# Transformer stack with gated mixing, stick-breaking, sparse and memory attention blocks

A Trainium2 kernel in raw Bass, and a series of changes to it. Each change is traced through the code, then its result is given.

The kernel runs a stack of gated mixing, feed-forward, attention and memory layers over 256 tokens of width 1024. SP streams the weights as numbered units through `raw`; ScalarE copies each unit into `w_hi`, VectorE forms the remainder in `w_lo`, and TensorE takes three products per pair of high and low parts. Column and row products gather in the four `acc` banks, while transposes and scores pass through the four `tb` banks, which are numbered in one running sequence. Pool builds masks, loads gains and computes the reciprocal square roots. Counting semaphores order everything: `s_hi`, `s_lo` and `s_used` for weight units, `s_turned` and `s_tfree` for `tb` banks, `s_read` for `acc` blocks, and `s_dch` through `link` inside VectorE.

## The inputs

The reference program's inputs, by name, type and shape:

~~~text
x: float32 [1, 256, 1024]
a_norm: float32 [1, 1024]
a_w_in: float32 [1, 1024, 4096]
a_sgu_norm: float32 [1, 2048]
a_w_spatial: float32 [1, 8, 128, 128]
a_b_spatial: float32 [1, 8, 128]
a_w_out: float32 [1, 2048, 1024]
kv_norm: float32 [1024]
w_kv: float32 [1024, 2048]
b_norm: float32 [1, 1024]
b_w_q: float32 [1, 1024, 1024]
b_rel_bias: float32 [1, 16, 513]
b_w_o: float32 [1, 1024, 1024]
ffn_norm: float32 [2, 1024]
ffn_w_gate_up: float32 [2, 1024, 5632]
ffn_w_down: float32 [2, 2816, 1024]
final_norm: float32 [1024]
mem_2: float32 [1, 256, 1024]
positions_2: int32 [1, 256]
ffn1_norm_2: float32 [1, 1024]
ffn1_wg_2: float32 [1, 1024, 2816]
ffn1_wu_2: float32 [1, 1024, 2816]
ffn1_wd_2: float32 [1, 2816, 1024]
mix_norm_2: float32 [1, 1024]
w_in_2: float32 [1, 1024, 2840]
nsa_q_norm_2: float32 [1, 64]
nsa_kc_norm_2: float32 [1, 64]
nsa_ks_norm_2: float32 [1, 64]
nsa_kw_norm_2: float32 [1, 64]
cmp_pos_k_2: float32 [1, 32, 64]
cmp_w1_k_2: float32 [1, 2048, 256]
cmp_w2_k_2: float32 [1, 256, 64]
cmp_pos_v_2: float32 [1, 32, 64]
cmp_w1_v_2: float32 [1, 2048, 256]
cmp_w2_v_2: float32 [1, 256, 64]
w_out_2: float32 [1, 1024, 1024]
mem_x_norm_2: float32 [1, 1024]
mem_kv_norm_2: float32 [1, 1024]
mem_wq_2: float32 [1, 1024, 256]
mem_wk_2: float32 [1, 1024, 256]
mem_wv_2: float32 [1, 1024, 256]
mem_q_norm_2: float32 [1, 64]
mem_k_norm_2: float32 [1, 64]
mem_wo_2: float32 [1, 256, 1024]
ffn2_norm_2: float32 [1, 1024]
ffn2_wg_2: float32 [1, 1024, 2816]
ffn2_wu_2: float32 [1, 1024, 2816]
ffn2_wd_2: float32 [1, 2816, 1024]
~~~

## The kernel

This version passes the check below. Parts that the changes do not touch are left out, as marked.

~~~python
from contextlib import ExitStack
import numpy as np
import concourse.bass as bass
from concourse import mybir
P = 128
F32 = mybir.dt.float32
F32R = mybir.dt.float32r
I32 = mybir.dt.int32
ALU = mybir.AluOpType
ACT = mybir.ActivationFunctionType
AX_X = mybir.AxisListType.X
TOK = 256
TT = TOK // P
D = 1024
KD = D // P
HEAD = 64
SCALE = HEAD ** -0.5
EPS = 1e-6
NEG = -1e30
A_DFF = 2048
A_GROUPS = 8
FFN = 2816
FFN_BLK = 256
FFN_NB = FFN // FFN_BLK
FFN_KT = FFN // P
B_HEADS = 16
IN_COLS = 2840
MIX_HEADS = 8
MEM_HEADS = 4
N_CMP = 15
CMP_HID = 256
ROT = 16
THETA = 500000.0
MEM_AT = 5
UNIT = 2048
RING = 4
RAW = 3
BLK = 512
(G_A, G_FFN0, G_KV, G_B, G_FFN1, G_MEMKV, G_FINAL, G_FFN2, G_MIX, G_MEMX, G_FFN3) = range(11)
GAINS = [("a_norm", 0), ("ffn_norm", 0), ("kv_norm", 0), ("b_norm", 0), ("ffn_norm", D), ("mem_kv_norm_2", 0),
         ("final_norm", 0), ("ffn1_norm_2", 0), ("mix_norm_2", 0), ("mem_x_norm_2", 0), ("ffn2_norm_2", 0)]
(R_A, R_FFN0, R_KV, R_FFN1, R_MEM, R_FINAL, R_FFN2, R_MIX, R_MEMX, R_FFN3) = range(10)
R_GATE = 15
SQUARES = ([(r, t) for r in range(5) for t in range(2)] + [(5, 0), (6, 0), (5, 1), (6, 1)]
           + [(r, t) for r in range(7, 10) for t in range(2)])
RSQRTS = SQUARES[:2] + [(R_GATE, 0)] + SQUARES[2:]
Z_Q, Z_KC, Z_VC, Z_KS, Z_VS, Z_KW, Z_VW, Z_G, Z_SQ, Z_SK, Z_SV = (
    0, 512, 640, 768, 896, 1024, 1152, 1280, 1304, 1816, 2328)
TWO_PI = 2.0 * np.pi
PI_A = 6.28125
PI_B = float(np.float32(np.round((TWO_PI - PI_A) * 2.0 ** 20) / 2.0 ** 20))
PI_C = float(TWO_PI - PI_A - PI_B)
ROUND = 1.5 * 2.0 ** 23
PI_MAX = 3.1415925
def build(nc, ins, out):
    units = []
    def part(w, r0, kt, c0, n):
        return w[r0:r0 + kt * P, c0:c0 + n].rearrange("(k p) n -> p k n", p=P)
    def by_columns(w, n_cols, start=0):
        first = len(units)
        for c0 in list(range(start, n_cols, BLK)) + list(range(0, start, BLK)):
            n = min(BLK, n_cols - c0)
            for k0 in range(0, KD, 4):
                units.append((4, n, [(0, part(w, k0 * P, 4, c0, n))]))
        return first
    def by_rows(w, rows):
        first = len(units)
        for k0 in range(0, rows // P, 2):
            units.append((2, D, [(0, part(w, k0 * P, 2, 0, D))]))
        return first
    def gate_up(wg, wu, u_off):
        first = len(units)
        for b in range(FFN_NB):
            for k0 in range(0, KD, 4):
                units.append((4, BLK, [(0, part(wg, k0 * P, 4, b * FFN_BLK, FFN_BLK)),
                                       (FFN_BLK, part(wu, k0 * P, 4, u_off + b * FFN_BLK, FFN_BLK))]))
        return first
    def narrow(w):
        units.append((8, 256, [(0, part(w, 0, 8, 0, 256))]))
        return len(units) - 1
    def ffn_units(wg, wu, u_off, wd):
        g = gate_up(wg, wu, u_off)
        return g, by_rows(wd, FFN)
    U_WIN = by_columns(ins["a_w_in"], 2 * A_DFF, A_DFF)
    U_WOUT = by_rows(ins["a_w_out"], A_DFF)
    U_FFN = [ffn_units(ins["ffn_w_gate_up"][0], ins["ffn_w_gate_up"][0], FFN, ins["ffn_w_down"][0])]
    U_KV = by_columns(ins["w_kv"], 2 * D)
    U_Q = by_columns(ins["b_w_q"], D)
    U_O = by_rows(ins["b_w_o"], D)
    U_FFN.append(ffn_units(ins["ffn_w_gate_up"][1], ins["ffn_w_gate_up"][1], FFN, ins["ffn_w_down"][1]))
    U_FFN.append(ffn_units(ins["ffn1_wg_2"], ins["ffn1_wu_2"], 0, ins["ffn1_wd_2"]))
    U_MIN = by_columns(ins["w_in_2"], IN_COLS)
    U_CMP = len(units)
# ... lines 94 to 96 left out
    U_MKV = narrow(ins["mem_wk_2"])
    narrow(ins["mem_wv_2"])
    U_MOUT = by_rows(ins["w_out_2"], D)
    U_MQ = narrow(ins["mem_wq_2"])
    U_MEMO = by_rows(ins["mem_wo_2"], MEM_HEADS * HEAD)
    U_FFN.append(ffn_units(ins["ffn2_wg_2"], ins["ffn2_wu_2"], 0, ins["ffn2_wd_2"]))
    N_UNITS = len(units)
# ... lines 104 to 111 left out
    def blocks(k):
        c_at[0] += k
        return c_at[0] - k
    def banks(k):
        n_at[0] += k
        return n_at[0] - k
    def splits(k):
        m_at[0] += k
        return banks(k), m_at[0] - k
    def ffn_numbers(with_memory=False):
        tr = splits(4)
        c = blocks(FFN_NB)
        t, between = [], []
        for b in range(FFN_NB):
            if with_memory and b in (MEM_AT, MEM_AT + 1):
                n, m = splits(2)
                between.append((n - 2 * len(between), m - 2 * len(between)))
            t.append(splits(1))
        return dict(norm=tr, c=c, tr=t, cd=blocks(2), mem=between)
    def attention_order(n, ahead=1):
        order = [("S", i) for i in range(ahead)]
        for i in range(n):
            if i + ahead < n:
                order.append(("S", i + ahead))
            order.append(("P", i))
        return order
    def banks_list(n):
        return list(range(banks(n), n_at[0]))
    T_NORM_A = splits(4)
    C_WIN = blocks(8)
    MIX_ORDER = []
# ... lines 143 to 147 left out
    N_MIX = banks(16)
    M_MIX = m_at[0]
    m_at[0] += 8
    C_WOUT = blocks(2)
    F = [ffn_numbers()]
    T_KV = splits(4)
    T_Q = splits(4)
    C_KV = blocks(4)
    N_KT = banks(4)
    C_Q = blocks(2)
    N_QT = banks(4)
    N_ATT1 = banks_list(24)
    K_ATT1 = 0
    T_O = splits(4)
    C_O = blocks(2)
    F.append(ffn_numbers(True))
    T_MEM = F[1]["mem"]
    F.append(ffn_numbers())
    T_MIX2 = splits(4)
    C_MIN = blocks(6)
    N_CSEL = banks(1)
    N_CHID = banks(1)
    N_STQ = banks(4)
    N_HEADS = banks(3)
    N_CHT = banks(1)
    C_MKV = blocks(1)
    N_SB = banks_list(2)
    N_CKV = banks(2)
    N_SB += banks_list(2)
    N_CKT = banks(1)
    N_SB += banks_list(2)
    N_CS = banks(2)
    N_SB += banks_list(2)
    N_CP = banks(1)
    N_SB += banks_list(2)
    N_CO = banks(2)
    N_SB += banks_list(2)
    N_SW = banks_list(24)
    K_SW = 12
    T_MO = splits(4)
    C_MO = blocks(2)
    T_MX = splits(4)
    C_MQ = blocks(1)
    N_MQT = banks(2)
    N_MATT = banks_list(8)
    K_MATT = 24
    T_MEMO = splits(1)
    C_MEMO = blocks(2)
    F.append(ffn_numbers())
    with ExitStack() as ctx:
        def sb(name, shape, dt=F32, where=ctx):
            return where.enter_context(nc.sbuf_tensor(name, shape, dt))
        def sem(name):
            return ctx.enter_context(nc.semaphore(name))
        acc = [ctx.enter_context(nc.psum_tensor(f"acc{i}", [P, BLK], F32)) for i in range(4)]
        tb = [ctx.enter_context(nc.psum_tensor(f"turn{i}", [P, BLK], F32)) for i in range(4)]
        raw = sb("raw", [P, RAW, UNIT])
        w_hi = sb("w_hi", [P, RING, UNIT], F32R)
        w_lo = sb("w_lo", [P, RING, UNIT], F32R)
        xt = [sb("xt0", [P, 2, KD, TOK], F32R)]
        with ExitStack() as s:
            xt.append(sb("xt1", [P, 2, KD, TOK], F32R, where=s))
        with ExitStack() as s:
            mqk = sb("mqk", [P, TT, 8, HEAD], where=s)
            mval = sb("mval", [P, TT, 256], where=s)
            msq = sb("msq", [P, TT, 8, HEAD], where=s)
            mqt = sb("mqt", [P, 4, TOK], where=s)
        sb("under_xt1", [P, 2 * KD * TOK])
        X = sb("X", [P, TT, D])
        xn = sb("xn", [P, TT, D])
        ident = sb("ident", [P, P])
        gain_rows = sb("gain_rows", [P, 2, D])
        causal = sb("causal", [P, TOK])
        later = sb("later", [P, TOK])
        earlier = sb("earlier", [P, TOK])
        cmp_add = sb("cmp_add", [P, TT, 16])
        cmp_keep = sb("cmp_keep", [P, TT, 16])
# ... lines 225 to 283 left out
            nm2 = sb("nm2", [P, 12, 4], where=s)
            sum2 = sb("sum2", [P, 2, TT, 8], where=s)
            rs2 = sb("rs2", [P, 2, TT, 8], where=s)
            with ExitStack() as s2:
                cmp_hl = [sb(f"cmp_{x}", [P, 2, 16, 32], F32R, where=s2) for x in ("high", "low")]
            pt2 = sb("pt2", [P, 2, BLK], where=s)
            vbd = sb("vbd", [P, 8, HEAD], where=s)
            hidg = sb("hidg", [32, 2, CMP_HID], where=s)
        with ExitStack() as s:
            mss = sb("mss", [P, 16], where=s)
            mrs = sb("mrs", [P, 16], where=s)
            sc3 = sb("sc3", [P, 2, BLK], where=s)
            pt3 = sb("pt3", [P, 2, BLK], where=s)
            mx3 = sb("mx3", [P, 4, 4], where=s)
            nm3 = sb("nm3", [P, 4, 4], where=s)
            sum3 = sb("sum3", [P, TT, 4], where=s)
            rs3 = sb("rs3", [P, TT, 4], where=s)
        nr = work[:, 0:1536].rearrange("p (t h d) -> p t h d", t=TT, d=HEAD)
        cmp_a = work[:, 1536:2048].rearrange("p (c g i) -> p c g i", c=2, g=2)
        cmp_g = work[:, 2048:3072].rearrange("p (c l n) -> p c l n", c=2, l=16)
# ... lines 304 to 348 left out
        s_cg = sem("cmp_inputs")
        s_chi = sem("cmp_high")
        s_clo = sem("cmp_low")
        s_chid = sem("cmp_hidden")
        s_ckn = sem("cmp_key_normed")
        s_cmx = sem("cmp_shifted")
        s_cexp = sem("cmp_exp")
        s_cp = sem("cmp_probs")
        s_sig = sem("sigmoids")
        s_a = sem("stick_weights")
        s_sbpv = sem("stick_pv")
        s_sbo = sem("stick_out")
        s_mq = sem("mem_q_ready")
        s_dch = sem("vector_chain")
        s_pch = sem("pool_chain")
        s_out = sem("stored")
        def xt_hl(buf):
            return lambda hl, k: xt[buf][:, hl, k, :]
        def uvt(hl, k):
            return xt[k // KD][:, hl, k % KD, :]
        def ht_hl(hl, k):
            return ht[:, hl, k, :]
        def norms_at(g):
            return g if g <= G_FINAL else g - 1
        def xt_rows(buf, hl, t, q):
            return xt[buf][:, hl, 4 * q:4 * q + 4, t * P:(t + 1) * P]
        def pair(src, hl, k):
            first = src(hl, k)
            return bass.AP(first.tensor, first.offset, [list(first.ap[0]), [1, BLK]])
        def rev(ap, n):
            return bass.AP(ap.tensor, ap.offset + n - 1, [list(x) for x in ap.ap[:-1]] + [[-1, n]])
        def spread(ap, dims):
            return bass.AP(ap.tensor, ap.offset, [list(ap.ap[0])] + dims)
        def items_of(tiles, causal_tiles=True, which=0):
            found = []
            for t in range(TT):
                nk = P * (t + 1) if causal_tiles else TOK
                nh = BLK // nk
                for half in range(2):
                    for j0 in range(0, tiles, nh):
                        found.append((t, half, nk, list(range(j0, j0 + nh)), which))
            return found
        ITEMS1 = items_of(8)
        ITEMS2 = items_of(4)
        ITEMS_SW = ITEMS2 + items_of(4, which=1)
# ... lines 394 to 396 left out
        def _(sp):
            for t in range(TT):
                sp.dma_start(X[:, t, :], ins["x"][0, t * P:(t + 1) * P, :]).then_inc(s_x[t], 16)
            for u, (kt, n, parts) in enumerate(units):
                if u >= RAW:
                    sp.wait_ge(s_lo, u - RAW + 1)
                slot = raw[:, u % RAW, 0:kt * n].rearrange("p (k n) -> p k n", k=kt)
                for c0, src in parts:
# ... lines 405 to 414 left out
        def _(pool):
            chain = [0]
            def link(i):
                chain[0] += 1
                i.then_inc(s_pch, 1)
                pool.wait_ge(s_pch, chain[0])
            def across(src, n):
                return bass.AP(src.tensor, src.offset, [[0, P], [1, n]])
            def load_gain(g):
                if g >= 2:
                    used = g - 2
                    if used == G_FINAL:
                        pool.wait_ge(s_xs, 2)
                    else:
                        pool.wait_ge(s_xn, 2 * norms_at(used) + 2)
                name, first = GAINS[g]
                src = bass.AP(ins[name].tensor, first, [[0, P], [1, D]])
                pool.dma_start(gain_rows[:, g % 2, :], src).then_inc(s_gain[g % 2], 16)
            load_gain(G_A)
            loads = [
# ... lines 435 to 439 left out
            nc.gpsimd.affine_select(out=ident[:], in_=ident[:], compare_op=ALU.not_equal, fill=1.0, base=0,
                                    pattern=[[-1, P]], channel_multiplier=1).then_inc(s_built, 1)
            pool.wait_ge(s_built, 1)
            nc.gpsimd.memset(halfpow[:], -0.5).then_inc(s_built, 1)
            pool.wait_ge(s_built, 2)
            finished = {}
            def rsqrt_of(dst, src, n, width, ready, value, done):
                pool.wait_ge(ready, value)
                link(nc.gpsimd.tensor_scalar(src, src, 1.0 / width, EPS, ALU.mult, ALU.add))
                nc.gpsimd.tensor_tensor(dst, src, halfpow[0:src.shape[0], 0:n], ALU.pow).then_inc(done, 1)
                finished[done] = finished.get(done, 0) + 1
                pool.wait_ge(done, finished[done])
            rows_at = [0]
            def row_rsqrts(n):
                for _ in range(n):
                    r, t = RSQRTS[rows_at[0]]
                    rows_at[0] += 1
                    if r == R_GATE:
                        rsqrt_of(rstd[:, r, :], ss[:, r, :], TT, A_DFF, s_vstat, 1, s_rstd)
                    else:
                        rsqrt_of(rstd[:, r, t:t + 1], ss[:, r, t:t + 1], 1, D, s_stat, SQUARES.index((r, t)) + 1, s_rstd)
            row_rsqrts(2)
            for dst, src in loads:
                pool.dma_start(dst, src).then_inc(s_const, 16)
            load_gain(G_FFN0)
            pool.wait_ge(s_const, 48)
            nc.gpsimd.memset(w_sp[HEAD:P, :, 0:HEAD], 0.0).then_inc(s_built, 1)
            pool.wait_ge(s_built, 3)
            link(nc.gpsimd.memset(causal[:], 0.0))
            link(nc.gpsimd.affine_select(out=causal[:], in_=causal[:], compare_op=ALU.is_ge, fill=NEG, base=P,
# ... lines 470 to 484 left out
            nc.gpsimd.affine_select(out=heads_of[:], in_=heads_of[:], compare_op=ALU.is_ge, fill=0.0, base=15,
                                    pattern=[[16, 8]], channel_multiplier=-1).then_inc(s_built, 1)
            pool.wait_ge(s_built, 4)
            row_rsqrts(3)
            load_gain(G_KV)
            row_rsqrts(2)
            load_gain(G_B)
            pool.wait_ge(s_read, F[0]["cd"] + 2)
            table = ins["b_rel_bias"]
            pool.dma_start(rel[:], bass.AP(table.tensor, 2 * TOK + 1 - 384, [[1, P], [2 * TOK + 1, B_HEADS], [1, TOK]])
                           ).then_inc(s_stage, 16)
            pool.wait_ge(s_stage, 16)
            nc.gpsimd.memset(rel[0:HEAD, :, 0:HEAD], NEG).then_inc(s_rel, 1)
            pool.wait_ge(s_rel, 1)
            load_gain(G_FFN1)
            row_rsqrts(2)
            load_gain(G_MEMKV)
            pool.wait_ge(s_tfree, F[1]["norm"][0] + 4)
            pool.dma_start(xn[:], ins["mem_2"][0].rearrange("(t p) d -> p t d", p=P)).then_inc(s_meml, 16)
            for i, name in enumerate(("mem_q_norm_2", "mem_k_norm_2")):
                pool.dma_start(mgain[:, i], across(ins[name], HEAD)).then_inc(s_meml, 16)
            row_rsqrts(2)
            load_gain(G_FINAL)
# ... lines 508 to 511 left out
            load_gain(G_MEMX)
            pool.wait_ge(s_read, F[2]["cd"] + 2)
            for i, v in enumerate(THETA ** (-np.arange(0, ROT, 2, dtype=np.float32) / np.float32(ROT))):
                link(nc.gpsimd.memset(freq[:, i:i + 1], float(np.float32(v))))
            link(nc.gpsimd.memset(posi[:], 0))
            for i, name in enumerate(("nsa_q_norm_2", "nsa_ks_norm_2", "nsa_kw_norm_2", "nsa_kc_norm_2")):
                pool.dma_start(gain12[:, i, :], across(ins[name], HEAD)).then_inc(s_mixl, 16)
            for i, x in enumerate("kv"):
                pool.dma_start(pe_t[:, i, :], ins[f"cmp_pos_{x}_t"]).then_inc(s_mixl, 16)
                pool.dma_start(w2[:, i], ins[f"cmp_w2_{x}_2"].rearrange("(m p) d -> p m d", p=P)).then_inc(s_mixl, 16)
            pool.dma_start(posi[:, 0:TT], ins["positions_t"]).then_inc(s_mixl, 16)
            for g in range(2):
                pool.dma_start(posi[16 * g:16 * g + N_CMP, 2:3], ins["positions_ends_t"]).then_inc(s_mixl, 16)
            rsqrt_of(hrs[:, 0:24], hss[:, 0:24], 24, HEAD, s_hsq, 1, s_hrs)
            rsqrt_of(hrs[0:32, 24:25], hss[0:32, 24:25], 1, HEAD, s_hsq, 2, s_hrs)
            row_rsqrts(2)
            load_gain(G_FFN3)
            rsqrt_of(mrs[:], mss[:], 16, HEAD, s_hsq, 3, s_hrs)
            row_rsqrts(2)
        @block.scalar
        def _(act):
            done = [0]
            def split_to(n):
                for u in range(done[0], min(n, N_UNITS)):
                    kt, w, _ = units[u]
                    act.wait_ge(s_loaded[u % RAW], arrived[u])
                    if u >= RING:
                        act.wait_ge(s_used, u - RING + 1)
                    nc.scalar.activation(w_hi[:, u % RING, 0:kt * w], raw[:, u % RAW, 0:kt * w],
                                         ACT.Copy).then_inc(s_hi, 1)
                done[0] = max(done[0], n)
            def squares(r, t, src, ready, value, plain=None):
                act.wait_ge(ready, value)
                at = SQUARES.index((r, t))
                if at:
                    act.wait_ge(s_stat, at)
                nc.scalar.activation(xn[:, t, :] if plain is None else plain, src[:, t, :], ACT.Square,
                                     accum_out=ss[:, r, t:t + 1]).then_inc(s_stat, 1)
            def high(n, dst):
                act.wait_ge(s_turned, n + 1)
                src = tb[n % 4][:]
                if len(dst.shape) == 3:
                    src = src.rearrange("p (k n) -> p k n", k=dst.shape[1])
                nc.scalar.activation(dst, src, ACT.Copy).then_inc(s_thi, 1)
            def high_rows(tr, buf, t):
                for q in range(2):
                    high(tr[0] + 2 * t + q, xt_rows(buf, 0, t, q))
            def norm_stage(r, w, c, tr, u_next, between=(2, 3, 4)):
                squares(r, 0, X, s_row, w + 1)
                split_to(u_next + between[0])
                high_rows(tr, 0, 0)
                split_to(u_next + between[1])
                squares(r, 1, X, s_read, c + 2)
                split_to(u_next + between[2])
                high_rows(tr, 0, 1)
            def ffn(f):
                u0, c0, tr = U_FFN[f][0], F[f]["c"], F[f]["tr"]
                for b in range(FFN_NB):
                    act.wait_ge(s_used, u0 + 2 * b + 2)
                    if b >= 2:
                        act.wait_ge(s_read, c0 + b - 1)
# ... lines 573 to 604 left out
            for b in range(8):
                act.wait_ge(s_used, U_WIN + 2 * b + 2)
                for t in range(TT):
                    last = nc.scalar.activation(uv[:, t, (b + 4) % 8 * BLK:((b + 4) % 8 + 1) * BLK],
# ... lines 609 to 620 left out
            for b in range(6):
# ... lines 622 to 624 left out
                else:
                    u_done = U_Q + 2 * (b - 4) + 2
                act.wait_ge(s_used, u_done)
                if b >= 4:
                    act.wait_ge(s_turned, N_KT + 2 * (b - 4) + 2)
# ... lines 630 to 656 left out
            for b in range(6):
                n = min(BLK, IN_COLS - b * BLK)
                act.wait_ge(s_used, U_MIN + 2 * b + 2)
                for t in range(TT):
                    last = nc.scalar.activation(z[:, t, b * BLK:b * BLK + n], acc[2 * ((C_MIN + b) % 2) + t][:, 0:n],
                                                ACT.Copy)
                last.then_inc(s_read, 1)
                split_to(U_MIN + 2 * b + 6)
                if b == 1:
                    act.wait_ge(s_ang, 1)
                    for i in range(2):
                        nc.scalar.activation(trig[:, i, :, 0, :], angr[:, i], ACT.Sin).then_inc(s_trig, 1)
                if b == 4:
                    act.wait_ge(s_cg, 4)
                    nc.scalar.activation(cmp_hl[0][:], cmp_g, ACT.Copy).then_inc(s_chi, 1)
            act.wait_ge(s_read, C_MIN + 6)
            nc.scalar.activation(gate[:], z[:, :, Z_G:Z_G + 24], ACT.Sigmoid).then_inc(s_gate, 1)
            act.wait_ge(s_turned, N_CHID + 1)
            nc.scalar.activation(hidg[:], tb[N_CHID % 4][0:32, :].rearrange("p (i m) -> p i m", i=2),
                                 ACT.Gelu_apprx_tanh).then_inc(s_chid, 1)
            split_to(U_MKV + 2)
            order = attention_order(6)
            for i in range(6):
                if i == 2:
                    act.wait_ge(s_used, U_MKV + 2)
                    for t in range(TT):
                        src = acc[2 * (C_MKV % 2) + t]
                        nc.scalar.activation(mqk[:, t, 4:8, :], src[:, 0:256].rearrange("p (h d) -> p h d", d=HEAD),
                                             ACT.Copy)
                        last = nc.scalar.activation(mval[:, t, :], src[:, 256:512], ACT.Copy)
                    last.then_inc(s_read, 1)
                    split_to(U_MOUT + 2)
                if i == 4:
# ... lines 690 to 696 left out
                else:
                    act.wait_ge(s_tfree, N_HEADS + 3)
                nc.scalar.activation(sc2[:, i % 2], tb[n % 4][:], ACT.Sigmoid, scale=SCALE).then_inc(s_sig, 1)
                nc.scalar.activation(sn2[:, i % 2], tb[n % 4][:], ACT.Sigmoid, scale=-SCALE).then_inc(s_sig, 1)
            softmax(ITEMS_SW, K_SW, sc_sw, nm2, lambda t, j, g, w: sum2[:, w, t, 4 * g + j:4 * g + j + 1])
            for t in range(TT):
                high_rows(T_MO, 0, t)
            split_to(U_MOUT + 4)
            norm_stage(R_MEMX, 5, C_MO, T_MX, U_MQ, (1, 1, 1))
            act.wait_ge(s_used, U_MQ + 1)
            for t in range(TT):
                last = nc.scalar.activation(mqk[:, t, 0:4, :], acc[2 * (C_MQ % 2) + t][:, 0:256].rearrange(
# ... lines 709 to 716 left out
        def _(dve):
            done = [0]
            chain = [0]
            V = nc.vector
            def link(i):
                chain[0] += 1
                i.then_inc(s_dch, 1)
                dve.wait_ge(s_dch, chain[0])
            def split_to(n):
                for u in range(done[0], min(n, N_UNITS)):
                    kt, w, _ = units[u]
                    dve.wait_ge(s_hi, u + 1)
                    V.tensor_tensor(w_lo[:, u % RING, 0:kt * w], raw[:, u % RAW, 0:kt * w],
                                    w_hi[:, u % RING, 0:kt * w].bitcast(F32), ALU.subtract).then_inc(s_lo, 1)
                done[0] = max(done[0], n)
            def low(n, m, dst, hi):
                dve.wait_ge(s_thi, m + 1)
                src = tb[n % 4][:]
                if len(dst.shape) == 3:
                    src = src.rearrange("p (k n) -> p k n", k=dst.shape[1])
                V.tensor_tensor(dst, src, hi.bitcast(F32), ALU.subtract).then_inc(s_tfree, 1)
            def low_pair(n, m, src, k):
                low(n, m, pair(src, 1, k), pair(src, 0, k))
            def low_rows(tr, buf, t):
                for q in range(2):
                    i = 2 * t + q
                    low(tr[0] + i, tr[1] + i, xt_rows(buf, 1, t, q), xt_rows(buf, 0, t, q))
            def scaled(src, r, g, t, dst=None, done=None):
                dve.wait_ge(s_rstd, RSQRTS.index((r, t)) + 1)
                dve.wait_ge(s_gain[g % 2], 16 * (g // 2 + 1))
                dst = xn if dst is None else dst
                V.scalar_tensor_tensor(dst[:, t, :], src[:, t, :], rstd[:, r, t:t + 1], gain_rows[:, g % 2, :],
                                       ALU.mult, ALU.mult).then_inc(s_xn if done is None else done, 1)
            def residual(w, c, u_last, t, factor=None):
                if t == 0:
                    dve.wait_ge(s_half, w + 1)
                else:
                    dve.wait_ge(s_used, u_last + 1)
                for half in range(2):
                    xs = X[:, t, half * BLK:(half + 1) * BLK]
# ... lines 757 to 795 left out
            def copy_bank(n, dst, cols=BLK):
                dve.wait_ge(s_turned, n + 1)
                V.tensor_copy(dst, tb[n % 4][:, 0:cols]).then_inc(s_tfree, 1)
# ... lines 799 to 876 left out
            def rel_bias(item):
                t, half, nk, js, _ = item
                first = rel[:, 2 * js[0] + half, 0:nk]
                return bass.AP(first.tensor, first.offset + nk - 1, [list(first.ap[0]), [2 * TOK, len(js)], [-1, nk]])
# ... lines 881 to 924 left out
            parts = ((0, 8, Z_Q), (8, 2, Z_KS), (10, 2, Z_KW))
            def z_heads(t, c0, nh):
                return z[:, t, c0:c0 + nh * HEAD].rearrange("p (h d) -> p h d", d=HEAD)
            for t in range(TT):
# ... lines 929 to 935 left out
                else:
                    r.then_inc(s_hsq, 1)
            split_to(U_MIN + 10)
            link(V.memset(cmp_g, 0.0))
            copy_bank(N_CSEL, cmp_a.rearrange("p c g i -> p (c g i)"))
            dve.wait_ge(s_tfree, N_CSEL + 1)
            for i in range(2):
                for g in range(2):
                    V.tensor_tensor(cmp_g[:, i, :, 16 * g:16 * g + N_CMP],
                                    spread(cmp_a[:, i, g, :], [[1, 16], [8, N_CMP]]),
                                    spread(pe_t[:, i, :], [[1, 16], [0, N_CMP]]), ALU.add).then_inc(s_cg, 1)
            split_to(U_MIN + 12)
            dve.wait_ge(s_chi, 1)
            V.tensor_tensor(cmp_hl[1][:], cmp_g, cmp_hl[0][:].bitcast(F32), ALU.subtract).then_inc(s_clo, 1)
            dve.wait_ge(s_hrs, 1)
            dve.wait_ge(s_trig, 2)
            link(V.tensor_copy(trig[:, :, :, 1, :], trig[:, :, :, 0, :]))
            for t in range(TT):
                for i, (h0, nh, c0) in enumerate(parts):
                    heads = nr[:, t, h0:h0 + nh, :]
                    if i == 0:
                        split_to(U_MIN + 13 + t)
                        link(V.tensor_tensor(heads.rearrange("p (j g) d -> p g j d", g=2),
                                             z_heads(t, c0, nh).rearrange("p (g j) d -> p g j d", g=2),
                                             spread(hrs[:, 12 * t:12 * t + 8], [[4, 2], [1, 4], [0, HEAD]]), ALU.mult))
                    else:
                        link(V.tensor_tensor(heads, z_heads(t, c0, nh),
                                             spread(hrs[:, 12 * t + h0:12 * t + h0 + nh], [[1, nh], [0, HEAD]]),
                                             ALU.mult))
                    link(V.tensor_tensor(heads, heads, spread(gain12[:, i, :], [[0, nh], [1, HEAD]]), ALU.mult))
            def rope(x, t, nh, a, b, rows=P):
                x16 = x[:, :, 0:ROT]
                for y, i in ((a, 1), (b, 0)):
                    cs = spread(trig[0:rows, i, t, :, :], [[0, nh], [1, ROT]])
                    link(V.tensor_tensor(y, x16, cs, ALU.mult))
                link(V.tensor_tensor(x[:, :, 0:8], a[:, :, 0:8], b[:, :, 8:16], ALU.subtract))
                return V.tensor_tensor(x[:, :, 8:16], a[:, :, 8:16], b[:, :, 0:8], ALU.add)
            split_to(U_CMP + 4)
            dve.wait_ge(s_chid, 1)
            V.memset(tiny[:], 0.0).then_inc(s_tfree, 1)
# ... lines 976 to 1001 left out
            def o_heads(t, c0):
                return z[:, t, Z_SQ + c0:Z_SQ + c0 + BLK].rearrange("p (h d) -> p h d", d=HEAD)
            def per_head(ap):
                return spread(ap, [[1, 8], [0, HEAD]])
            def heads3(ap):
                return ap.rearrange("p (h d) -> p h d", d=HEAD)
            shares = cmp_s.rearrange("p (t g j n) -> p t g j n", t=2, g=2, j=4)
            rows = cmp_s.rearrange("p (r n) -> p r n", n=16)
            def compressed_heads():
                n = N_CKV
                dve.wait_ge(s_turned, n + 1)
                V.tensor_copy(kcn[:, 2, :], tb[n % 4][0:32, 0:HEAD]).then_inc(s_tfree, 1)
                dve.wait_ge(s_tfree, n + 1)
                link(V.tensor_tensor(kcn[:, 0, :], kcn[:, 2, :], kcn[:, 2, :], ALU.mult))
                V.tensor_reduce(hss[0:32, 24:25], kcn[:, 0, :], AX_X, ALU.add).then_inc(s_hsq, 1)
                dve.wait_ge(s_turned, n + 2)
                V.tensor_tensor(vbd[:], spread(tb[(n + 1) % 4][:], [[0, 8], [1, HEAD]]),
                                spread(heads_of[:], [[1, 8], [0, HEAD]]), ALU.mult).then_inc(s_tfree, 1)
            def compressed_keys():
                dve.wait_ge(s_hrs, 2)
                link(V.tensor_scalar(kcn[:, 0, :], kcn[:, 2, :], hrs[0:32, 24:25], None, ALU.mult))
                link(V.tensor_tensor(kcn[:, 0, :], kcn[:, 0, :], gain12[0:32, 3, :], ALU.mult))
                link(rope(kcn[:, 0:1, :], 2, 1, rot_a[0:32, 0:1, :], rot_b[0:32, 0:1, :], 32))
                V.tensor_copy(kcn[:, 1, :], kcn[:, 0, :]).then_inc(s_ckn, 1)
                copy_bank(N_CKT, kct[:], 32)
            def compressed_scores():
                for g in range(2):
                    n = N_CS + g
                    dve.wait_ge(s_turned, n + 1)
                    V.tensor_tensor(shares[:, :, g],
                                    tb[n % 4][:, 0:P].rearrange("p (t j n) -> p t j n", t=2, j=4),
                                    spread(cmp_add[:], [[16, 2], [0, 4], [1, 16]]), ALU.add).then_inc(s_tfree, 1)
                dve.wait_ge(s_tfree, N_CS + 2)
                link(V.tensor_reduce(cmx[:], rows, AX_X, ALU.max))
                V.tensor_tensor(rows, rows, spread(cmx[:], [[1, 16], [0, 16]]), ALU.subtract).then_inc(s_cmx, 1)
            def compressed_shares():
                dve.wait_ge(s_cexp, 1)
                for g in range(2):
                    p4 = shares[:, :, g]
                    V.tensor_tensor(p4, p4, spread(cmp_keep[:], [[16, 2], [0, 4], [1, 16]]), ALU.mult).then_inc(s_cp, 1)
                dve.wait_ge(s_cp, 2)
                link(V.tensor_reduce(csum[:, 0, :], rows, AX_X, ALU.add))
# ... lines 1044 to 1049 left out
            def compressed_out():
                for t in range(TT):
                    n = N_CO + t
                    dve.wait_ge(s_turned, n + 1)
                    V.tensor_tensor(o_heads(t, 0), heads3(tb[n % 4][:]), per_head(wgt[:, 0, t, :]), ALU.mult
                                    ).then_inc(s_tfree, 1)
# ... lines 1056 to 1058 left out
            for pos, (what, i) in enumerate(order):
# ... lines 1060 to 1068 left out
                c0 = P * (1 - t)
                if what == "S":
                    dve.wait_ge(s_sig, 2 * i + 2)
                    for e in range(nh):
                        seg = slice(e * nk, (e + 1) * nk)
                        r = V.tensor_tensor_scan(rev(scan2[:, i % 2, seg], nk), rev(sn2[:, i % 2, seg], nk),
                                                 rev(later[:, c0:c0 + nk], nk), 1.0, ALU.mult, ALU.max)
                        if e == 0:
                            r.then_inc(s_tfree, 1)
                    a3 = sc2[:, i % 2, :].rearrange("p (h k) -> p h k", h=nh)
                    s3 = scan2[:, i % 2, :].rearrange("p (h k) -> p h k", h=nh)
                    link(V.tensor_tensor(a3, a3, spread(earlier[:, c0:c0 + nk], [[0, nh], [1, nk]]), ALU.mult))
                    V.tensor_tensor(a3[:, :, 0:nk - 1], a3[:, :, 0:nk - 1], s3[:, :, 1:nk], ALU.mult).then_inc(s_a, 1)
                else:
                    if i >= 2:
                        dve.wait_ge(s_sbpv, i - 1)
                    copy_bank(n, pt2[:, i % 2, :])
            dve.wait_ge(s_sbpv, 6)
            for t in range(TT):
                V.tensor_copy(o_heads(t, BLK), heads3(acc[t][:])).then_inc(s_sbo, 1)
            def causal_bias(item):
                t, half, nk, js, _ = item
                return spread(causal[:, P * (1 - t):P * (1 - t) + nk], [[0, len(js)], [1, nk]])
# ... lines 1092 to 1110 left out
            link(V.tensor_tensor(msq[:].rearrange("p t h d -> p (t h) d"), all_heads, all_heads, ALU.mult))
            V.tensor_reduce(mss[:], msq[:].rearrange("p t h d -> p (t h) d"), AX_X, ALU.add).then_inc(s_hsq, 1)
            dve.wait_ge(s_hrs, 3)
            link(V.tensor_tensor(all_heads, all_heads, spread(mrs[:], [[1, 16], [0, HEAD]]), ALU.mult))
            for t in range(TT):
# ... lines 1116 to 1125 left out
            for t in range(TT):
                V.tensor_tensor(xn[:, t, 0:256].rearrange("p (h d) -> p h d", d=HEAD),
                                acc[t][:, 0:256].rearrange("p (h d) -> p h d", d=HEAD),
                                spread(rs3[:, t, :], [[1, 4], [0, HEAD]]), ALU.mult).then_inc(s_o, 1)
            low_pair(T_MEMO[0], T_MEMO[1], xt_hl(0), 0)
            norm_stage(6, C_MEMO, U_MEMO, None, R_FFN3, G_FFN3, F[3]["norm"])
# ... lines 1132 to 1135 left out
        def _(pe):
            mm = nc.tensor.matmul
            def take(n):
                if n >= 4:
                    pe.wait_ge(s_tfree, n - 3)
                return tb[n % 4]
            def turn(n, sources, before=None):
                b = take(n)
                for i, src in enumerate(sources):
                    last = nc.tensor.transpose(b[:, i * P:(i + 1) * P], src, ident[:])
                    if i == 0 and before:
                        last.then_inc(before, 1)
                last.then_inc(s_turned, 1)
            def turn_out(tr, src):
                for i in range(4):
                    turn(tr[0] + i, [src(i // 2, k) for k in range(4 * (i % 2), 4 * (i % 2) + 4)])
            def product(o, lhs, rhs, start, stop):
                mm(o, lhs[0], rhs[0], start=start, stop=False)
                mm(o, lhs[0], rhs[1], start=False, stop=False)
                return mm(o, lhs[1], rhs[0], start=False, stop=stop)
            def weights(u, k, n, c0=0, w=None):
                w = n if w is None else w
                return [x[:, u % RING, k * n + c0:k * n + c0 + w] for x in (w_hi, w_lo)]
            def by_columns_unit(u, c, src, k0, last_k):
                kt, n, _ = units[u]
                if k0 == 0 and c >= 2:
                    pe.wait_ge(s_read, c - 1)
                pe.wait_ge(s_lo, u + 1)
                for k in range(kt):
                    for t in range(TT):
# ... lines 1166 to 1169 left out
            def by_columns_block(u, c, src):
                for i in range(2):
                    by_columns_unit(u + i, c, src, 4 * i, KD - 1)
# ... lines 1173 to 1229 left out
            def turn_rows(tr, g, t, ready=None):
                pe.wait_ge(s_xn, 2 * norms_at(g) + t + 1)
                for q in range(2):
                    turn(tr[0] + 2 * t + q, [xn[:, t, k * P:(k + 1) * P] for k in range(4 * q, 4 * q + 4)])
# ... lines 1234 to 1236 left out
                def turn_hidden(b):
                    pe.wait_ge(s_read, c0 + b + 1)
                    turn(tr[b][0], [hh[:, b % 2, t, k * P:(k + 1) * P] for k in range(2) for t in range(TT)])
# ... lines 1240 to 1314 left out
            def turn_qk(n, b, c):
                pe.wait_ge(s_read, c + 1)
                for i in range(2):
                    turn(n + i, [qk[:, b, t, (2 * i + k) * P:(2 * i + k + 1) * P] for k in range(2) for t in range(TT)])
# ... lines 1319 to 1346 left out
            for b in range(2, 6):
                by_columns_block(U_MIN + 2 * b, C_MIN + b, xt_hl(0))
                if b == 2:
# ... lines 1350 to 1359 left out
                    last.then_inc(s_turned, 1)
            pe.wait_ge(s_clo, 1)
            b = take(N_CHID)
            for i in range(2):
                for l in range(16):
                    u = U_CMP + 2 * i + l // 8
                    if l % 8 == 0:
                        pe.wait_ge(s_lo, u + 1)
                    last = product(b[0:32, i * CMP_HID:(i + 1) * CMP_HID], [x[:, i, l, :] for x in cmp_hl],
                                   weights(u, l % 8, CMP_HID), l == 0, l == 15)
                    if l % 8 == 7 and (i, l) != (1, 15):
                        last.then_inc(s_used, 1)
            last.then_inc(s_turned, 1)
            pe.wait_ge(s_read, C_MIN + 6)
# ... lines 1374 to 1378 left out
            for i in range(3):
                turn(N_HEADS + i, [nr[:, t, h:h + 2, :] for h in (4 * i, 4 * i + 2) for t in range(TT)])
            pe.wait_ge(s_chid, 1)
            b = take(N_CHT)
            for i in range(2):
                for m in range(2):
                    last = nc.tensor.transpose(b[:, (2 * i + m) * 32:(2 * i + m + 1) * 32],
                                               hidg[:, i, m * P:(m + 1) * P], ident[0:32, 0:32])
            last.then_inc(s_turned, 1)
            def compressed_heads():
                for i in range(2):
                    u = U_MKV + i
                    pe.wait_ge(s_lo, u + 1)
                    for k in range(KD):
                        for t in range(TT):
                            last = product(acc[2 * (C_MKV % 2) + t][:, i * 256:(i + 1) * 256],
                                           [xt[1][:, hl, k, t * P:(t + 1) * P] for hl in range(2)],
                                           weights(u, k, 256), k == 0, k == KD - 1)
                    last.then_inc(s_used, 1)
                pe.wait_ge(s_tfree, N_CHT + 1)
                b = take(N_CKV)
                for m in range(2):
                    last = mm(b[0:32, 0:HEAD], hid[:, m, :], w2[:, 0, m, :], start=m == 0, stop=m == 1)
                last.then_inc(s_turned, 1)
                b = take(N_CKV + 1)
                for m in range(2):
                    last = mm(b[:, 0:HEAD], hidrep[:, m, :], w2[:, 1, m, :], start=m == 0, stop=m == 1)
                last.then_inc(s_turned, 1)
            def compressed_keys():
                pe.wait_ge(s_ckn, 1)
                b = take(N_CKT)
                nc.tensor.transpose(b[:, 0:32], kcn[:, 0:2, :], ident[0:32, 0:32]).then_inc(s_turned, 1)
            def compressed_scores():
                pe.wait_ge(s_tfree, N_CKT + 1)
                for g in range(2):
                    b = take(N_CS + g)
                    rows = slice(64 * g, 64 * g + 64)
                    for t in range(TT):
                        for j in range(4):
# ... lines 1418 to 1421 left out
            def compressed_shares():
                pe.wait_ge(s_cp, 2)
                b = take(N_CP)
                for t in range(TT):
                    last = nc.tensor.transpose(b[:, t * P:(t + 1) * P], cmp_s[:, t * P:(t + 1) * P],
                                               ident[:])
                last.then_inc(s_turned, 1)
            def compressed_out():
                pe.wait_ge(s_tfree, N_CP + 1)
                for t in range(TT):
                    b = take(N_CO + t)
                    last = mm(b[:], cmp_st[:, t * P:(t + 1) * P], vbd[:].rearrange("p h d -> p (h d)"), start=True, stop=True)
                    last.then_inc(s_turned, 1)
# ... lines 1435 to 1451 left out
            for t in range(TT):
# ... lines 1453 to 1455 left out
                else:
                    pe.wait_ge(s_lo, U_MQ + 1)
                pe.wait_ge(s_tfree, T_MX[0] + 2 * t + 2)
                for k in range(KD):
                    last = product(acc[2 * (C_MQ % 2) + t][:, 0:256],
                                   [xt[0][:, hl, k, t * P:(t + 1) * P] for hl in range(2)],
                                   weights(U_MQ, k, 256), k == 0, k == KD - 1)
            last.then_inc(s_used, 1)
            pe.wait_ge(s_mq, 4)
            for i in range(2):
# ... lines 1466 to 1479 left out
_WEIGHTS = ["a_w_in", "a_w_out", "w_kv", "b_w_q", "b_w_o", "ffn_w_gate_up", "ffn_w_down", "ffn1_wg_2", "ffn1_wu_2",
            "ffn1_wd_2", "w_in_2", "cmp_w1_k_2", "cmp_w1_v_2", "cmp_w2_k_2", "cmp_w2_v_2", "w_out_2", "mem_wq_2",
            "mem_wk_2", "mem_wv_2", "mem_wo_2", "ffn2_wg_2", "ffn2_wu_2", "ffn2_wd_2"]
_PLAIN = ["x", "mem_2", "a_norm", "ffn_norm", "kv_norm", "b_norm", "ffn1_norm_2", "mix_norm_2", "mem_x_norm_2",
          "mem_kv_norm_2", "ffn2_norm_2", "a_sgu_norm", "b_rel_bias", "final_norm", "nsa_q_norm_2", "nsa_ks_norm_2",
          "nsa_kw_norm_2", "nsa_kc_norm_2", "mem_q_norm_2", "mem_k_norm_2"]
def kernel(**inputs):
# ... lines 1487 to 1497 left out
    for name, a in arrays.items():
        sent[f"in_{name}"] = a
        aps[name] = nc.dram_tensor(f"in_{name}", a.shape, mybir.dt.from_np(a.dtype), kind="ExternalInput").ap()
        if name in _WEIGHTS and len(a.shape) == 3 and a.shape[0] == 1:
            aps[name] = aps[name][0]
    out = nc.dram_tensor("out", (1, TOK, D), F32, kind="ExternalOutput").ap()
# ... lines 1504 to 1507 left out
~~~

## The check

Each version is built for the chip and then run in the instruction-level simulator with its race detector on. The run must end, and the outputs must be finite and agree with the reference within bounds. A version can fail by a data race (a PSUM bank conflict among them), a semaphore race, a deadlock, NaN or inf, wrong values, a read of memory that it has not written, or a refusal by the build. The simulator fills memory that was never written with NaN and refuses most reads of bytes that still belong to an earlier tile.

## Change 1, to the kernel above

~~~diff
--- before.py
+++ after.py
@@ -355,6 +355,7 @@
         s_cexp = sem("cmp_exp")
         s_cp = sem("cmp_probs")
         s_sig = sem("sigmoids")
+        s_seen = sem("stick_masked")
         s_a = sem("stick_weights")
         s_sbpv = sem("stick_pv")
         s_sbo = sem("stick_out")
@@ -523,7 +524,15 @@
             for g in range(2):
                 pool.dma_start(posi[16 * g:16 * g + N_CMP, 2:3], ins["positions_ends_t"]).then_inc(s_mixl, 16)
             rsqrt_of(hrs[:, 0:24], hss[:, 0:24], 24, HEAD, s_hsq, 1, s_hrs)
-            rsqrt_of(hrs[0:32, 24:25], hss[0:32, 24:25], 1, HEAD, s_hsq, 2, s_hrs)
+            for i in range(6):
+                if i == 2:
+                    rsqrt_of(hrs[0:32, 24:25], hss[0:32, 24:25], 1, HEAD, s_hsq, 2, s_hrs)
+                t, half, nk, js, _ = ITEMS2[i]
+                a3 = sc2[:, i % 2, :].rearrange("p (h k) -> p h k", h=len(js))
+                pool.wait_ge(s_sig, 2 * i + 1)
+                nc.gpsimd.tensor_tensor(a3, a3, spread(earlier[:, P * (1 - t):P * (1 - t) + nk], [[0, len(js)], [1, nk]]),
+                                        ALU.mult).then_inc(s_seen, 1)
+                pool.wait_ge(s_seen, i + 1)
             row_rsqrts(2)
             load_gain(G_FFN3)
             rsqrt_of(mrs[:], mss[:], 16, HEAD, s_hsq, 3, s_hrs)
@@ -954,7 +963,6 @@
                 for i, (h0, nh, c0) in enumerate(parts):
                     heads = nr[:, t, h0:h0 + nh, :]
                     if i == 0:
-                        split_to(U_MIN + 13 + t)
                         link(V.tensor_tensor(heads.rearrange("p (j g) d -> p g j d", g=2),
                                              z_heads(t, c0, nh).rearrange("p (g j) d -> p g j d", g=2),
                                              spread(hrs[:, 12 * t:12 * t + 8], [[4, 2], [1, 4], [0, HEAD]]), ALU.mult))
@@ -963,6 +971,10 @@
                                              spread(hrs[:, 12 * t + h0:12 * t + h0 + nh], [[1, nh], [0, HEAD]]),
                                              ALU.mult))
                     link(V.tensor_tensor(heads, heads, spread(gain12[:, i, :], [[0, nh], [1, HEAD]]), ALU.mult))
+                if t == 0:
+                    dve.wait_ge(s_chi, 1)
+                    V.tensor_tensor(cmp_hl[1][:], cmp_g, cmp_hl[0][:].bitcast(F32), ALU.subtract).then_inc(s_clo, 1)
+                split_to(U_MIN + 13 + t)
             def rope(x, t, nh, a, b, rows=P):
                 x16 = x[:, :, 0:ROT]
                 for y, i in ((a, 1), (b, 0)):
@@ -1075,9 +1087,11 @@
                                                  rev(later[:, c0:c0 + nk], nk), 1.0, ALU.mult, ALU.max)
                         if e == 0:
                             r.then_inc(s_tfree, 1)
+                        if e == nh - 1:
+                            link(r)
                     a3 = sc2[:, i % 2, :].rearrange("p (h k) -> p h k", h=nh)
                     s3 = scan2[:, i % 2, :].rearrange("p (h k) -> p h k", h=nh)
-                    link(V.tensor_tensor(a3, a3, spread(earlier[:, c0:c0 + nk], [[0, nh], [1, nk]]), ALU.mult))
+                    dve.wait_ge(s_seen, i + 1)
                     V.tensor_tensor(a3[:, :, 0:nk - 1], a3[:, :, 0:nk - 1], s3[:, :, 1:nk], ALU.mult).then_inc(s_a, 1)
                 else:
                     if i >= 2:
~~~

The change has Pool multiply `sc2` by `earlier` and signal `s_seen`, drops that multiply from the vector engine, links the last scan, adds a subtraction into `cmp_hl[1]` inside the `t` loop, and moves `split_to`. Two things are to be checked: whether TensorE reads `cmp_hl[1]` only after both subtractions into it, and whether every access of `sc2[:, i % 2]` is ordered across ScalarE, Pool and the vector engine.

`IN_COLS = 2840` gives six blocks of two units, so `U_CMP` is `U_MIN + 12`, and `split_to(U_MIN + 12)` leaves `s_lo` at that count. TensorE passes `pe.wait_ge(s_clo, 1)` after the first subtraction, but its first product with `cmp_hl` needs `s_lo` at `U_CMP + 1`. Only `split_to(U_MIN + 13 + t)` at `t == 0` raises that, and it stands behind the second subtraction. VectorE's queue is strict FIFO, as the Trainium skill's PSUM page states, so both writes precede the reads. The `link` calls between the subtractions order the pair.

For item i ScalarE writes `sc2` and raises `s_sig` to 2i + 1. Pool waits for that, multiplies in place and raises `s_seen` to i + 1. VectorE's product with `s3` waits for i + 1 and raises `s_a`. ScalarE's refill was already ordered behind that product, so it now follows Pool too.

The dropped multiply's `link` had also covered the scans; `link(r)` on scan `nh - 1` takes that over.

Verdict: it passes the check.

Result: the version passed the check.

## Change 2, on top of change 1

This one passes the check and is taken as given; a later change starts from it.

~~~diff
--- before.py
+++ after.py
@@ -675,7 +675,7 @@
                     act.wait_ge(s_ang, 1)
                     for i in range(2):
                         nc.scalar.activation(trig[:, i, :, 0, :], angr[:, i], ACT.Sin).then_inc(s_trig, 1)
-                if b == 4:
+                if b == 3:
                     act.wait_ge(s_cg, 4)
                     nc.scalar.activation(cmp_hl[0][:], cmp_g, ACT.Copy).then_inc(s_chi, 1)
             act.wait_ge(s_read, C_MIN + 6)
@@ -686,7 +686,7 @@
             split_to(U_MKV + 2)
             order = attention_order(6)
             for i in range(6):
-                if i == 2:
+                if i == 3:
                     act.wait_ge(s_used, U_MKV + 2)
                     for t in range(TT):
                         src = acc[2 * (C_MKV % 2) + t]
@@ -954,8 +954,6 @@
                                     spread(cmp_a[:, i, g, :], [[1, 16], [8, N_CMP]]),
                                     spread(pe_t[:, i, :], [[1, 16], [0, N_CMP]]), ALU.add).then_inc(s_cg, 1)
             split_to(U_MIN + 12)
-            dve.wait_ge(s_chi, 1)
-            V.tensor_tensor(cmp_hl[1][:], cmp_g, cmp_hl[0][:].bitcast(F32), ALU.subtract).then_inc(s_clo, 1)
             dve.wait_ge(s_hrs, 1)
             dve.wait_ge(s_trig, 2)
             link(V.tensor_copy(trig[:, :, :, 1, :], trig[:, :, :, 0, :]))
~~~

## Change 3, on top of change 2

~~~diff
--- before.py
+++ after.py
@@ -1085,8 +1085,6 @@
                                                  rev(later[:, c0:c0 + nk], nk), 1.0, ALU.mult, ALU.max)
                         if e == 0:
                             r.then_inc(s_tfree, 1)
-                        if e == nh - 1:
-                            link(r)
                     a3 = sc2[:, i % 2, :].rearrange("p (h k) -> p h k", h=nh)
                     s3 = scan2[:, i % 2, :].rearrange("p (h k) -> p h k", h=nh)
                     dve.wait_ge(s_seen, i + 1)
@@ -1397,16 +1395,16 @@
                     last = nc.tensor.transpose(b[:, (2 * i + m) * 32:(2 * i + m + 1) * 32],
                                                hidg[:, i, m * P:(m + 1) * P], ident[0:32, 0:32])
             last.then_inc(s_turned, 1)
+            def memory_product(i):
+                u = U_MKV + i
+                pe.wait_ge(s_lo, u + 1)
+                for k in range(KD):
+                    for t in range(TT):
+                        last = product(acc[2 * (C_MKV % 2) + t][:, i * 256:(i + 1) * 256],
+                                       [xt[1][:, hl, k, t * P:(t + 1) * P] for hl in range(2)],
+                                       weights(u, k, 256), k == 0, k == KD - 1)
+                last.then_inc(s_used, 1)
             def compressed_heads():
-                for i in range(2):
-                    u = U_MKV + i
-                    pe.wait_ge(s_lo, u + 1)
-                    for k in range(KD):
-                        for t in range(TT):
-                            last = product(acc[2 * (C_MKV % 2) + t][:, i * 256:(i + 1) * 256],
-                                           [xt[1][:, hl, k, t * P:(t + 1) * P] for hl in range(2)],
-                                           weights(u, k, 256), k == 0, k == KD - 1)
-                    last.then_inc(s_used, 1)
                 pe.wait_ge(s_tfree, N_CHT + 1)
                 b = take(N_CKV)
                 for m in range(2):
@@ -1416,7 +1414,9 @@
                 for m in range(2):
                     last = mm(b[:, 0:HEAD], hidrep[:, m, :], w2[:, 1, m, :], start=m == 0, stop=m == 1)
                 last.then_inc(s_turned, 1)
+                memory_product(0)
             def compressed_keys():
+                memory_product(1)
                 pe.wait_ge(s_ckn, 1)
                 b = take(N_CKT)
                 nc.tensor.transpose(b[:, 0:32], kcn[:, 0:2, :], ident[0:32, 0:32]).then_inc(s_turned, 1)
~~~

The change removes `link(r)` after the last scan of each item and splits the memory products into two `memory_product` calls, placed in TensorE's `compressed_heads` and `compressed_keys`. Two things are to be checked: whether every scan's write of `scan2` is complete before the multiply reads `s3`, and whether ScalarE's wait for `s_used` at `i == 3` is met without TensorE needing later ScalarE work.

Item 0 has `t` = 0, so `nk` is 128 and `nh` is 4: four `V.tensor_tensor_scan` calls write the four segments of `scan2[:, 0]`. The first raises `s_tfree`, the others raise nothing, and VectorE waits for none of them. In the version it starts from, `link(r)` held VectorE on `s_dch` until the last scan was done. What now stands before the multiply is `dve.wait_ge(s_seen, i + 1)`. That count comes from Pool, which waits for `s_sig` at 1, ScalarE's write of `sc2`, and for no scan. The multiply therefore reads `s3[:, :, 1:nk]` unordered behind the scans. The Trainium skill's VectorE page says that the drain between two VectorE operations does not make such a read safe, so a chip can return stale columns too.

At `i == 3` ScalarE has read item 2 from bank `N_CKV + 3`. TensorE takes its next bank in `compressed_keys`, where `memory_product(1)` stands ahead of `pe.wait_ge(s_ckn, 1)`, so `s_used` reaches `U_MKV + 2` without later ScalarE work. The race on `scan2` is met earlier, at item 0.

Verdict: it fails with a data race.

Result: the version failed with a data race.

~~~text
RaceCondition: Single-core race (core 0)
READ(work) without proper synchronization with prior op WRITE(work) which is DVE instruction #504, but this READ is only synchronized with DVE instructions through #496.
Prior Instruction I-2995 : DVE TensorScalarPtr wait:S[sigmoids]>=2 out=[dt.float32@work_set+2175:[[3072, 128], [-1, 128]]] in=[dt.float32@work_set+1151:[[3072, 128], [-1, 128]], 1, dt.float32@later_set+255:[[256, 128], [-1, 128]]] op0=AluOpType.mult reverse0=False op1=AluOpType.max reverse1=False apply_transpose=False is_tensor_scalar_addr=False is_scalar_tensor_tensor=True is_tensor_tensor_scan=True negate_second_output=False  update:S[bank_read]++1
[cut]
~~~

## Change 4, to the kernel above

~~~diff
--- before.py
+++ after.py
@@ -1385,16 +1385,16 @@
                     last = nc.tensor.transpose(b[:, (2 * i + m) * 32:(2 * i + m + 1) * 32],
                                                hidg[:, i, m * P:(m + 1) * P], ident[0:32, 0:32])
             last.then_inc(s_turned, 1)
+            def memory_product(i):
+                u = U_MKV + i
+                pe.wait_ge(s_lo, u + 1)
+                for k in range(KD):
+                    for t in range(TT):
+                        last = product(acc[2 * (C_MKV % 2) + t][:, i * 256:(i + 1) * 256],
+                                       [xt[1][:, hl, k, t * P:(t + 1) * P] for hl in range(2)],
+                                       weights(u, k, 256), k == 0, k == KD - 1)
+                last.then_inc(s_used, 1)
             def compressed_heads():
-                for i in range(2):
-                    u = U_MKV + i
-                    pe.wait_ge(s_lo, u + 1)
-                    for k in range(KD):
-                        for t in range(TT):
-                            last = product(acc[2 * (C_MKV % 2) + t][:, i * 256:(i + 1) * 256],
-                                           [xt[1][:, hl, k, t * P:(t + 1) * P] for hl in range(2)],
-                                           weights(u, k, 256), k == 0, k == KD - 1)
-                    last.then_inc(s_used, 1)
                 pe.wait_ge(s_tfree, N_CHT + 1)
                 b = take(N_CKV)
                 for m in range(2):
@@ -1404,7 +1404,9 @@
                 for m in range(2):
                     last = mm(b[:, 0:HEAD], hidrep[:, m, :], w2[:, 1, m, :], start=m == 0, stop=m == 1)
                 last.then_inc(s_turned, 1)
+                memory_product(0)
             def compressed_keys():
+                memory_product(1)
                 pe.wait_ge(s_ckn, 1)
                 b = take(N_CKT)
                 nc.tensor.transpose(b[:, 0:32], kcn[:, 0:2, :], ident[0:32, 0:32]).then_inc(s_turned, 1)
~~~

The change splits the memory key and value products into `memory_product`, called with 0 at the end of TensorE's `compressed_heads` and with 1 at the start of `compressed_keys`. Two things are to be checked: whether the `acc` columns written by `memory_product(0)` survive until ScalarE evacuates them, and whether ScalarE's wait for `s_used` at `i == 2` is met without TensorE needing anything ScalarE issues later.

The printed `blocks` calls ahead of `C_MKV` add up to 8 + 2 + 13 + 4 + 2 + 2 + 13 + 13 + 6 = 63, so the memory products use `acc[2]` and `acc[3]`. The stick outputs gather in `acc[0]` and `acc[1]`, read as `heads3(acc[t][:])`, and scores go to `tb`. `memory_product(1)` writes columns 256 to 511 of the same two banks. Its `start` clears written bits and not data, and columns 0 to 255 are already closed by `stop` at k = 7. They survive.

`order` begins S0, S1, P0, S2, and the numbers run `N_CKV`, `N_CKV + 1`, `N_SB[2]`, `N_SB[3]`, `N_CKT`, so `compressed_keys` follows S2. S2's `take` needs `s_tfree` at `N_CKV`, raised by item 1's first scan after `s_sig` 4. P0's weights, item 0, need `s_sig` 2. ScalarE issued both items before `i == 2`, and `split_to(U_MKV + 2)` before its loop. VectorE splits both units before its own `compressed_heads`, because in the kernel above both products stood ahead of the `N_CKV` turn that it waits for. `memory_product(1)` then precedes `pe.wait_ge(s_ckn, 1)`, so `s_used` reaches `U_MKV + 2` while ScalarE waits.

Verdict: it passes the check.

Result: the version passed the check.
